# A change to a kernel

A Trainium2 kernel in raw Bass. Each change is traced through the code before it is run; then its result is given, and at the end why.

## The inputs

From the reference program:

~~~python
D_MODEL = 1024
BATCH = 1
SEQ = 512
DEPTH = 1
EPS = 1e-6
SSM_EXPAND = 2
D_INNER = SSM_EXPAND * D_MODEL
SSM_HEAD_DIM = 64
N_SSM_HEADS = D_INNER // SSM_HEAD_DIM
N_SSM_GROUPS = 4
D_STATE = 128
SSM_CONV = 4
SSM_CHUNK = 128
CONV_DIM = D_INNER + 2 * N_SSM_GROUPS * D_STATE
D_SC = D_MODEL
SC_CONV = 3
N_ATT_HEADS = 16
ATT_HEAD_DIM = 64
ATT_V_DIM = 64
Q_LORA = 384
KV_LORA = 256
N_IDX_HEADS = 8
D_IDX = 64
TOPK_MAX = 256
Q_BLOCK = 128
ATT_SCALE = ATT_HEAD_DIM ** -0.5
IDX_SCALE = (N_IDX_HEADS * D_IDX) ** -0.5
N_EXPERT_GROUPS = 4
EXPERTS_PER_GROUP = 4
N_EXPERTS = N_EXPERT_GROUPS * EXPERTS_PER_GROUP
D_EXPERT = 512
TOP_K_EXPERTS = 2
SPLIT_SIZES = (D_INNER, CONV_DIM, N_SSM_HEADS,
               D_SC, D_SC, D_SC,
               Q_LORA, KV_LORA, D_IDX, N_IDX_HEADS,
               D_MODEL, D_MODEL, D_MODEL)
SPLIT_POINTS = tuple(int(v) for v in np.cumsum(SPLIT_SIZES)[:-1])
N_IN = int(sum(SPLIT_SIZES))
F32 = jnp.float32
~~~

The reference program's inputs, by name, type and shape:

~~~text
x: float32 [1, 512, 1024]
norm1_g: float32 [1, 1024]
w_in: float32 [1, 1024, 12008]
ssm_conv_w: float32 [1, 4, 3072]
ssm_conv_b: float32 [1, 3072]
ssm_dt_bias: float32 [1, 32]
ssm_a_log: float32 [1, 32]
ssm_d: float32 [1, 32]
ssm_norm_g: float32 [1, 2048]
ssm_w_out: float32 [1, 2048, 1024]
sc_conv_w: float32 [1, 3, 1024]
sc_w_out: float32 [1, 1024, 1024]
att_q_norm_g: float32 [1, 384]
att_kv_norm_g: float32 [1, 256]
idx_k_norm_g: float32 [1, 64]
att_w_uq: float32 [1, 384, 16, 64]
idx_w_q: float32 [1, 384, 8, 64]
att_w_uk: float32 [1, 16, 64, 256]
att_w_uv: float32 [1, 16, 256, 64]
att_w_out: float32 [1, 1024, 1024]
mix_w_out: float32 [1, 1024, 1024]
norm2_g: float32 [1, 1024]
moe_w_group: float32 [1, 1024, 4]
moe_b_group: float32 [1, 4]
moe_w_expert: float32 [1, 1024, 16]
moe_b_expert: float32 [1, 16]
moe_w_gate: float32 [1, 16, 1024, 512]
moe_w_up: float32 [1, 16, 1024, 512]
moe_w_down: float32 [1, 16, 512, 1024]
final_norm_g: float32 [1024]
~~~

## The kernel

This version passes the check below. Parts that the changes do not touch are left out, as marked.

~~~python
from contextlib import ExitStack
import numpy as np
import concourse.bass as bass
from concourse import mybir
F32 = mybir.dt.float32
F32R = mybir.dt.float32r
U32 = mybir.dt.uint32
I32 = mybir.dt.int32
ALU = mybir.AluOpType
ACT = mybir.ActivationFunctionType
AX_X = mybir.AxisListType.X
P = 128
D = 1024
S = 512
KT = D // P
TT = S // P
EPS = 1e-6
D_INNER = 2048
SSM_HEADS = 32
# ... lines 20 to 23 left out
SC_TAPS = 3
Q_LORA = 384
QT = Q_LORA // P
KV_LORA = 256
RT = KV_LORA // P
# ... lines 29 to 48 left out
C_KG = C_QG + QT
C_SC = C_KG + 1
# ... lines 51 to 53 left out
NCOL = C_G2 + KT
# ... lines 55 to 62 left out
class Marks:
    def __init__(self, eng, sem):
        self.eng, self.sem, self.n, self.base = eng, sem, 0, 0
    def mark(self, ins):
        ins.then_inc(self.sem, 1)
        self.n += 1
    def settle(self):
        self.eng.wait_ge(self.sem, self.base + self.n)
    def loop(self, i, per):
        self.before, self.per = self.n, per
        self.base, self.n = i * per + self.n, 0
    def end(self, reps):
        assert self.n == self.per, (self.n, self.per)
        self.base, self.n = 0, self.before + reps * self.per
def build(nc, t, debug=None):
    with ExitStack() as ctx:
# ... lines 79 to 81 left out
        def sem(name):
            if name not in sems:
                sems[name] = ctx.enter_context(nc.semaphore(name))
            return sems[name]
        def over(first, *names):
            with ExitStack() as undo:
                return [undo.enter_context(nc.sbuf_tensor(name or f"under{at}", [P, n], F32R)) for at, (name, n) in enumerate(names, first)]
# ... lines 89 to 94 stand in the diff
        WA = sb("WA", [P, 4096])
        WB = sb("WB", [P, 4096])
        WC = sb("WC", [P, 4096])
        WD = sb("WD", [P, 4096])
        arena = sb("arena", [P, 21504])
        cols = sb("cols", [P, NCOL])
# ... lines 101 to 106 left out
        dt_sb = sb("dt_sb", [P, TT, SSM_HEADS])
        da_sb = sb("da_sb", [P, TT, SSM_HEADS])
        ex_sb = sb("ex_sb", [P, 3, TT, SSM_HEADS])
        psum = [ctx.enter_context(nc.psum_tensor(f"bank{b}", [P, 512], F32)) for b in range(8)]
# ... lines 111 to 125 left out
        cqT, at = part(0, QT, S)
        kvn, at = part(at, TT, KV_LORA)
        kvnT, at = part(at, RT, S)
# ... lines 129 to 134 stand in the diff
        kdup, at = part(at, TT, 2 * D_IDX)
        qiT, at = part(at, 4, S)
        relu, at = part(at, 2, S)
# ... lines 138 to 144 stand in the diff
        assert at <= 21504
        qT = WD[:, 0:1024].rearrange("p (j s) -> p j s", j=2)
        olT = WD[:, 1024:2048].rearrange("p (j s) -> p j s", j=2)
# ... lines 148 to 151 left out
        xsT, at = part(at_local, 6, S)
        conv, at = part(at, 2, S)
        xdt, at = part(at, TT, S)
        xend, at = part(at, 2, S)
        decay, at = part(at, 2, 4, P)
        da_tri, at = part(at, 2, 4, P)
        mix_m, at = part(at, 4, 4, P)
        y, at = part(at, TT, S)
# ... lines 160 to 170 left out
        hH, hL = parts(split_a, 0, KT), parts(split_b, 0, KT)
        ynH, ynL = parts(split_cd, 0, 16), parts(split_e, 0, 16)
        gH, gL = parts(split_cd, 0, KT), parts(split_cd, 4096, KT)
        oH, oL = parts(split_e, 0, KT), parts(split_e, 4096, KT)
        land = [arena[:, a:a + 1024] for a in (at_local + 3072, at_local, at_local + 1024, at_local + 2048)]
        unitH, unitL = ([buf[:, a + j * 1024:a + j * 1024 + 1024] for buf in (unit01, unit23) for a in (0, 2048)] for j in range(2))
# ... lines 177 to 180 left out
        h2, at = part(0, TT, D)
# ... lines 182 to 185 left out
        gath, at = part(at_local, 2, D)
        hgT, at = part(at, 2, KT, P)
        sg, at = part(at, F_EXP)
        hid, at = part(at, F_EXP)
        hidT, at = part(at, FT, P)
        yt, at = part(at, D)
# ... lines 192 to 199 left out
        first, second, chosen, place, ahead, beyond, big = (rsc[:, j, :].rearrange("p (c e) -> p c e", c=TT) for j in (1, 2, 19, 20, 21, 8, 9))
# ... lines 201 to 210 left out
        sc_in = oT[:].rearrange("p k s -> p (k s)")[:, 0:6 * S].rearrange("p (a b c) -> p a b c", a=2, b=3)
        sq = WD[:, 3072:4096]
        wa_kv = WA[:, 0:KT * KVC].rearrange("p (k n) -> p k n", k=KT)
# ... lines 214 to 220 stand in the diff
        rstd2 = small[:, 20:32]
        m8 = small[:, 32:40]
# ... lines 223 to 232 left out
        def _(sp):
            sp.dma_start(x_sb, t["x"].rearrange("t p d -> p t d")).then_inc(sem("x_loaded"), 16)
            sp.dma_start(cols[:], t["cols"]).then_inc(sem("params_loaded"), 16)
            sp.dma_start(rows[:], t["rows"].broadcast_to([P, NROW])).then_inc(sem("params_loaded"), 16)
            sp.dma_start(WA[:, 0:KT * KVC], t["w_kv"]).then_inc(sem("w_kv_loaded"), 16)
# ... lines 238 to 250 stand in the diff
                sp.dma_start(WC[:, 0:1280], t["w_qk"][hg]).then_inc(sem("w_qk_loaded"), 16)
                if not first:
                    sp.wait_ge(sem("head_done"), hg * 14)
# ... lines 254 to 259 stand in the diff
                if not first:
                    sp.wait_ge(sem("conv_in"), g * 6 - 2)
                sp.dma_start(WA[:], t["w_ssm_x"][g]).then_inc(sem("w_ssm_x_loaded"), 16)
                if not first:
                    sp.wait_ge(sem("conv_in"), g * 6)
                sp.dma_start(WB[:, 0:2048], t["w_ssm_bc"][g]).then_inc(sem("w_ssm_bc_loaded"), 16)
                if first:
                    sp.wait_ge(sem("head_done"), 14 * TT)
# ... lines 268 to 274 stand in the diff
            def load_unit(U, u):
                sp.dma_start(land[u], t["w_units"][U]).then_inc(sem(f"unit{u}_loaded"), 16)
# ... lines 277 to 279 left out
            load_unit(1, 1)
# ... lines 281 to 300 stand in the diff
            sp.dma_start(WA[:], t["w_gate"][0]).then_inc(sem("w_gate0_loaded"), 16)
            sp.dma_start(WB[:], t["w_up"][0]).then_inc(sem("w_up0_loaded"), 16)
            sp.dma_start(WC[:], t["w_down"][0]).then_inc(sem("w_down0_loaded"), 16)
# ... lines 304 to 312 left out
            sp.sem_inc(sem("e_y_stored"), 16)
            sp.sem_inc(sem("x_y_stored"), 16)
            def reload(T, u):
                sp.wait_ge(sem("e_gate_done"), T + 1)
                sp.dma_start(flat(w_exp[u][0]), t["w_gate"][T + 2]).then_inc(sem(f"w_gate{u}_loaded"), 16)
                sp.wait_ge(sem("e_up_done"), T + 1)
                sp.dma_start(flat(w_exp[u][1]), t["w_up"][T + 2]).then_inc(sem(f"w_up{u}_loaded"), 16)
                sp.wait_ge(sem("e_down_done"), 2 * T + 2)
                sp.dma_start(flat(w_exp[u][2]), t["w_down"][T + 2]).then_inc(sem(f"w_down{u}_loaded"), 16)
# ... lines 322 to 346 left out
            if debug:
                debug(sp, sem, dict(oT=oT, ynT=ynT, x2=x2, hT=hT, cqT=cqT, kvn=kvn, kvnT=kvnT, kidxT=kidxT, bias=bias, gatedT=gatedT, dt_sb=dt_sb, ex_sb=ex_sb))
        @block.gpsimd
        def _(pool):
# ... lines 351 to 357 left out
            pool.memset(sc_u, 0.0).then_inc(sem("ones_ready"), 1)
# ... lines 359 to 364 left out
            pool.affine_select(out=bias[:, 0:P], in_=bias[:, 0:P], compare_op=ALU.is_ge, fill=-BIG, base=0,
# ... lines 366 to 373 stand in the diff
                pool.affine_select(out=dg, in_=dg, compare_op=ALU.is_ge, fill=UNSEEN, base=0,
                                   pattern=[[-1, P]], channel_multiplier=1).then_inc(sem("score_hidden"), 1)
# ... lines 376 to 406 stand in the diff
                        pool.wait_ge(sem("conv_in"), g * 6 + 1)
# ... lines 408 to 414 left out
                for c in range(TT):
                    if c < TT - 1:
# ... lines 417 to 419 left out
                        ex = ex_sb[:, 1, c, bass.ds(g * GH, GH)].unsqueeze(2).to_broadcast([P, GH, HEAD])
                        pool.tensor_tensor(heads(xend[:, c % 2]), heads(xdt[:, c]), ex, ALU.mult).then_inc(sem("xend_ready"), 1)
# ... lines 422 to 443 stand in the diff
            pool.wait_ge(sem("h2_stored"), 16)
            for T in range(EXPERTS + 1):
                if T >= 2:
                    pool.wait_ge(sem("e_hg_turned"), T - 1)
                pool.indirect_dma_start(out=gath[:, T % 2, :], out_offset=None, in_=h2_dram,
                                        in_offset=bass.IndirectOffsetOnAxis(ap=token_of[:, T:T + 1], axis=0)
                                        ).then_inc(sem(f"e_hg{T % 2}_loaded"), 16)
            pool.wait_ge(sem("e_hg_turned"), EXPERTS + 1)
            pool.sem_inc(sem("place_ready"), 1)
            n_extra = pool.value_load(extra_of[0:1, 7:8], min_val=0, max_val=EXTRA)
            with pool.Fori(0, EXTRA) as x:
                with pool.If(x < n_extra):
                    pool.wait_ge(sem("x_hg_turned"), x + 1)
                    pool.tensor_tensor(r16, r16, r16, ALU.add)
                    pool.tensor_copy(place_now[:], token_of[:, bass.ds(x + EXPERTS, 1)]).then_inc(sem("place_ready"), 1)
# ... lines 459 to 465 left out
            for c in range(TT):
                if c >= 2:
                    pool.wait_ge(sem("rows_added"), 2 * c - 2)
                for m in range(2):
                    pool.indirect_dma_start(out=pick[:, c % 2, m, :], out_offset=None, in_=y_dram,
                                            in_offset=bass.IndirectOffsetOnAxis(ap=slot_of[:, m, c:c + 1], axis=0)
                                            ).then_inc(sem(f"rows{c % 2}_loaded"), 16)
# ... lines 473 to 475 left out
        def _(pe):
# ... lines 477 to 483 left out
            for n, (w, cn, ready) in enumerate((
                    (wa_kv, KVC, "w_kv_loaded"), (wb_q, Q_LORA, "w_q_loaded"), (wc_dt, SSM_HEADS, "w_dt_loaded"))):
                pe.wait_ge(sem(ready), 16)
# ... lines 487 to 499 stand in the diff
                b = 4 + j % 4
                if j >= 4:
                    pe.wait_ge(sem("latents_taken"), j - 3)
                for c in range(TT):
                    src = (qraw[:, c, j * P:(j + 1) * P] if j < QT else
                           kvn[:, c, (j - QT) * P:(j - QT + 1) * P] if j < QT + RT else kdup[:, c, :])
                    ins = pe.transpose(psum[b][:, c * P:(c + 1) * P], src, ident[:])
                ins.then_inc(sem("latents_turned"), 1)
# ... lines 508 to 514 stand in the diff
            pe.wait_ge(sem("latents_taken"), QT + RT + 1)
# ... lines 516 to 521 left out
            for b in range(1, TT):
                for h in range(IDX_HEADS):
                    if n >= 2:
                        pe.wait_ge(sem("dots_taken"), n - 1)
                    half = slice(64 * (h % 2), 64 * (h % 2) + 64)
                    pe.matmul(psum[6 + n % 2][:, 0:(b + 1) * P], qiT[half, h // 2, b * P:(b + 1) * P],
# ... lines 528 to 541 stand in the diff
                def head(k):
# ... lines 543 to 553 left out
                def out_heads(b):
# ... lines 555 to 557 left out
                    bank = head(10 + b)
# ... lines 559 to 564 left out
                for j in range(2):
                    bank = head(j)
# ... lines 567 to 570 left out
                for h in range(HQ):
                    for r in range(RT):
                        bank = head(2 + h * RT + r)
# ... lines 574 to 622 left out
            def scan_group(g):
# ... lines 624 to 627 left out
                def gate_z(c):
                    bank = pair("z", c)
# ... lines 630 to 677 left out
            with pe.Fori(1, GROUPS) as g:
# ... lines 679 to 717 stand in the diff
            for b in range(8):
# ... lines 719 to 789 left out
        def _(act):
            act.wait_ge(sem("params_loaded"), 32)
            for k in range(KT):
                act.wait_ge(sem("x_turned"), k + 1)
                act.activation(hT[:, k, :], psum[k][:], ACT.Copy, scale=cols[:, C_G1 + k:C_G1 + k + 1]).then_inc(sem("hT_ready"), 1)
            for c in range(TT):
                act.wait_ge(sem("kq_projected"), c + 1)
                act.activation(kvraw[:, c, :], psum[c][:, 0:KVC], ACT.Copy).then_inc(sem("kv_taken"), 1)
# ... lines 798 to 806 stand in the diff
                if j < QT:
                    ins = act.activation(cqT[:, j, :], src, ACT.Copy, scale=cols[:, C_QG + j:C_QG + j + 1])
                elif j < QT + RT:
                    ins = act.activation(kvnT[:, j - QT, :], src, ACT.Copy)
                else:
# ... lines 812 to 818 stand in the diff
            n = 0
            for b in range(1, TT):
                for h in range(IDX_HEADS):
                    act.wait_ge(sem("dots_ready"), n + 1)
                    if n >= 2:
# ... lines 824 to 840 stand in the diff
                def take_head(k):
# ... lines 842 to 859 left out
                for s in range(19):
                    if s < 16:
                        act.wait_ge(sem("max_ready"), hg * 16 + s + 1)
# ... lines 863 to 868 stand in the diff
                        take_head(10 + s // 4 - 2)
                take_head(13)
            act.sem_inc(sem("btok_ready"), 1)
            act.sem_inc(sem("pair_taken"), 2)
            act.sem_inc(sem("conv_ready"), 2)
            act.wait_ge(sem("olat_taken"), 8 * TT + 2)
            def take_conv(g):
                for j in range(6):
                    act.wait_ge(sem("conv_out"), g * 6 + j + 1)
                    act.activation(xsT[:, j, :], conv[:, j % 2], ACT.Silu,
                                   bias=cols[:, bass.ds(C_CONV + TAPS + g * 30 + j * 5, 1)]).then_inc(sem("conv_ready"), 1)
            def take_pair(g, first, end):
                for k in range(first, end):
                    kind, c = PAIR[k]
                    bank = psum[6 + k % 2][:]
# ... lines 884 to 893 left out
            def take_scan(g):
                take_pair(g, 4, 6)
                act.wait_ge(sem("b_turned"), g + 1)
                act.activation(b_tok, psum[4][:], ACT.Copy).then_inc(sem("btok_ready"), 1)
# ... lines 898 to 900 left out
            with act.Fori(1, GROUPS) as g:
# ... lines 902 to 912 stand in the diff
            def gate(q, used, first=False):
                act.wait_ge(sem("unit_used"), used)
# ... lines 915 to 953 stand in the diff
            act.wait_ge(sem("rt_in"), 1)
            act.activation(rsc[:, 2, 0:16], rsc[:, 1, 0:16], ACT.Exp).then_inc(sem("rt_exp"), 1)
            act.wait_ge(sem("rt_in"), 2)
            act.activation(rsc[:, 10, 0:4], rsc[:, 10, 0:4], ACT.Exp).then_inc(sem("rt_exp"), 1)
            def expert_tile(T, pre):
# ... lines 959 to 962 left out
                act.activation(hidT.rearrange("p f j -> p (f j)"), psum[4][:], ACT.Copy).then_inc(sem(pre + "hidT_ready"), 1)
                for half in range(2):
# ... lines 965 to 967 left out
                    act.activation(yt[:, half * 512:(half + 1) * 512], psum[5 + half][:], ACT.Copy).then_inc(sem(pre + "y_taken"), 1)
            act.wait_ge(sem("planned"), 1)
            for pre in ("e_", "x_"):
                act.sem_inc(sem(pre + "sg_ready"), 1)
                act.sem_inc(sem(pre + "hidT_ready"), 1)
                act.sem_inc(sem(pre + "y_taken"), 2)
# ... lines 974 to 981 left out
        def _(dve):
            own = Marks(dve, sem("dve_own"))
# ... lines 984 to 987 left out
            dve.tensor_scalar(ms, ms, 1.0 / D, EPS, ALU.mult, ALU.add).then_inc(sem("ms_ready"), 1)
# ... lines 989 to 991 left out
            dve.wait_ge(sem("kv_taken"), TT)
# ... lines 993 to 1004 left out
            own.mark(dve.tensor_scalar(ms2[:, 4:8], ms2[:, 4:8], 1.0 / KV_LORA, EPS, ALU.mult, ALU.add))
            dve.tensor_scalar(ms2[:, 8:12], ms2[:, 8:12], 1.0 / D_IDX, EPS, ALU.mult, ALU.add).then_inc(sem("ms_ready"), 1)
            own.settle()
# ... lines 1008 to 1014 stand in the diff
            dve.tensor_tensor(da_sb[:], da_sb[:], dt_sb[:], ALU.max).then_inc(sem("dtabs_ready"), 1)
# ... lines 1016 to 1048 left out
            dve.scalar_tensor_tensor(out=da_sb[:], in0=dt_sb[:], scalar=-1.0, in1=ea, op0=ALU.mult, op1=ALU.mult).then_inc(sem("da_ready"), 1)
# ... lines 1050 to 1064 left out
            for b in range(1, TT):
                sc = bias[:, BIAS_AT[b]:BIAS_AT[b] + (b + 1) * P]
                dve.wait_ge(sem("score_hidden"), b)
                for r in range(TOPK // 8):
                    own.mark(dve.max(m8, sc))
                    own.settle()
# ... lines 1071 to 1078 stand in the diff
            with dve.Fori(0, TT) as hg:
                def largest(s):
# ... lines 1081 to 1112 left out
            with dve.Fori(0, GROUPS) as g:
                own.loop(i=g, per=6 * 3 + 2 * TT + 3 + 2)
                for j in range(6):
                    w = [cols[:, bass.ds(C_CONV + k + g * 30 + j * 5, 1)] for k in range(TAPS)]
                    a, src = conv[:, j % 2], psum[j][:]
# ... lines 1118 to 1175 left out
            def low_parts(dst, high, src, kn, at_split):
                for k in range(kn):
                    dve.wait_ge(sem("split_high"), at_split + k + 1)
# ... lines 1179 to 1185 stand in the diff
            low_parts(gL, gH, gatedT, KT, 16)
            low_parts(oL, oH, oT, KT, 16 + KT)
# ... lines 1188 to 1194 stand in the diff
                    own.settle()
                    m = mergedT[:, bass.ds(n, 1), :].rearrange("p o s -> p (o s)")
# ... lines 1197 to 1206 left out
            def mean_squares(name):
# ... lines 1208 to 1210 left out
                dve.tensor_scalar(ms, ms, 1.0 / D, EPS, ALU.mult, ALU.add).then_inc(sem(name), 1)
# ... lines 1212 to 1327 left out
            for c in range(TT):
                dve.wait_ge(sem(f"rows{c % 2}_loaded"), 32 * (c // 2) + 32)
# ... lines 1330 to 1345 left out
def tile_k(w, n=None):
    k, n = w.shape
    return np.ascontiguousarray(w.reshape(k // P, P, n).transpose(1, 0, 2).reshape(P, -1))
def layout(i):
    g = {k: np.asarray(v)[0] for k, v in i.items() if k not in ("x", "final_norm_g")}
    w_in = g["w_in"]
# ... lines 1352 to 1367 stand in the diff
    a["w_uv"] = g["att_w_uv"].reshape(4, HQ, RT, P, HEAD).transpose(0, 3, 1, 2, 4).reshape(4, P, -1)
    xs_, b_, c_ = xbc[:, :2048], xbc[:, 2048:2560], xbc[:, 2560:]
    a["w_ssm_x"] = np.stack([tile_k(xs_[:, 512 * q:512 * q + 512]) for q in range(GROUPS)])
# ... lines 1371 to 1378 stand in the diff
    a["w_router"] = tile_k(np.concatenate([g["moe_w_group"], g["moe_w_expert"]], 1))
    for n in ("gate", "up"):
# ... lines 1381 to 1406 left out
~~~

## The check

Each version is built for the chip and then run in the instruction-level simulator with its race detector on. The run must end, and the outputs must be finite and agree with the reference within bounds. A version can fail by a data race, a semaphore race, a deadlock, NaN or inf, wrong values, a read of memory that it has not written, or a refusal by the build. The simulator fills memory that was never written with NaN and refuses most reads of bytes that still belong to an earlier tile. The race detector takes semaphore waits and drains, with what follows from them, as order. Queue order serves between TensorE's matmuls and transposes, except in the row-tile case below; on another engine it does not order a compute instruction's write after an earlier compute instruction's read, whatever the distance. It also counts as data races, when nothing orders them, two engines on one PSUM bank and 32-partition quadrant, reads included; two matmuls from different row tiles of one tiling mode into one bank and quadrant; and two Pool instructions in which different Q7 cores both read or both write the same 16 partitions, the cores being counted from each operand's start partition. A wait on an engine's compute instruction covers its earlier compute instructions. Most reads of SBUF or PSUM bytes last written under another tensor's name are refused, padding included.

## Change 1, to the kernel above

~~~diff
--- before.py
+++ after.py
@@ -89,6 +89,7 @@
         unit01, _, split_a, split_b, split_cd, unit23, _, split_e = over(
             0, ("unit01", 4096), (None, 8192), ("split_a", 4096), ("split_b", 4096), ("split_cd", 8192),
             ("unit23", 4096), (None, 8192), ("split_e", 8192))
+        _, sc_unit01, _, sc_unit2 = over(8, (None, 7 * 4096 + 5376), ("sc_unit01", 4096), (None, 7970), ("sc_unit2", 2048))
         hT = sb("hT", [P, KT, S])
         gatedT = sb("gatedT", [P, KT, S])
         oT = sb("oT", [P, KT, S])
@@ -129,6 +130,7 @@
         kidxT, at = part(at, S)
         bias, at_att = part(at, P * (1 + 2 + 3 + 4))
         BIAS_AT = [0, P, 3 * P, 6 * P]
+        assert at_att == 5376
         x_sb, at = part(at_att, TT, D)
         kvraw, at = part(at, TT, KVC)
         qraw, at = part(at, TT, Q_LORA)
@@ -138,7 +140,7 @@
         sc_u, at = part(at, S + SC_TAPS - 1)
         sc_v, at = part(at, S)
         sc_w, at = part(at, S)
-        assert at <= 21504
+        assert at == 5376 + 4096 + 7970
         qlatT, at = part(at_att, HQ * RT, S)
         probs, at = part(at, RING, S)
         PT, at = part(at, 2, TT, HQ * P)
@@ -214,7 +216,9 @@
         wb_q = WB[:, 0:KT * Q_LORA].rearrange("p (k n) -> p k n", k=KT)
         wc_dt = WC[:, 0:KT * SSM_HEADS].rearrange("p (k n) -> p k n", k=KT)
         wd_idx = WD[:, 0:QT * 512].rearrange("p (k n) -> p k n", k=QT)
-        w_sc = [w[:, 0:KT * 3 * P].rearrange("p (k j n) -> p k j n", k=KT, j=3) for w in (WA, WB)]
+        sc_land = [WC[:, 1792:2816], WC[:, 2816:3840], WD[:, 2048:3072]]
+        sc_high, sc_low = ([sc_unit01[:, a:a + 1024] for a in (j * 1024, 2048 + j * 1024)] + [sc_unit2[:, j * 1024:j * 1024 + 1024]] for j in range(2))
+        SCU = 3 * KT
         ms = small[:, 0:4]
         rstd = small[:, 4:8]
         ms2 = small[:, 8:20]
@@ -238,13 +242,13 @@
             sp.dma_start(WB[:, 0:KT * Q_LORA], t["w_q"]).then_inc(sem("w_q_loaded"), 16)
             sp.dma_start(WC[:, 0:KT * SSM_HEADS], t["w_dt"]).then_inc(sem("w_dt_loaded"), 16)
             sp.dma_start(WD[:, 0:QT * 512], t["w_idx"]).then_inc(sem("w_idx_loaded"), 16)
-            for u in range(2):
-                sp.wait_ge(sem("kq_projected"), TT * (u + 1))
-                sp.dma_start([WA, WB][u][:, 0:KT * 3 * P], t["w_sc"][u]).then_inc(sem(f"w_sc{u}_loaded"), 16)
-            with sp.Fori(1, KT // 2) as i:
-                for u in range(2):
-                    sp.wait_ge(sem("sc_projected"), i * 6 - 6 + 3 * (u + 1))
-                    sp.dma_start([WA, WB][u][:, 0:KT * 3 * P], t["w_sc"][2 * i + u]).then_inc(sem(f"w_sc{u}_loaded"), 16)
+            for u in range(3):
+                sp.dma_start(sc_land[u], t["w_sc"][u]).then_inc(sem(f"unit{u}_loaded"), 16)
+            def load_sc(T):
+                for u in range(3):
+                    sp.wait_ge(sem("unit_low"), 3 * T + (u - 2))
+                    sp.dma_start(sc_land[u], t["w_sc"][3 * T + u]).then_inc(sem(f"unit{u}_loaded"), 16)
+            load_sc(1)
             def load_heads(hg, first=False):
                 if not first:
                     sp.wait_ge(sem("head_done"), hg * 14 - 4)
@@ -254,6 +258,8 @@
                 sp.dma_start(WC[:, 1280:1792], t["w_uv"][hg]).then_inc(sem("w_uv_loaded"), 16)
             sp.wait_ge(sem("kq_projected"), 3 * TT)
             load_heads(0, first=True)
+            with sp.Fori(2, KT) as T:
+                load_sc(T)
             with sp.Fori(1, TT) as hg:
                 load_heads(hg)
             def load_group(g, first=False):
@@ -268,7 +274,7 @@
                 else:
                     sp.wait_ge(sem("pair_done"), g * 16 - 20 + PAIR.index(("z", TT - 1)) + 1)
                 sp.dma_start(WC[:], t["w_z"][g]).then_inc(sem("w_z_loaded"), 16)
-            sp.wait_ge(sem("sc_projected"), 3 * KT)
+            sp.wait_ge(sem("unit_used"), SCU)
             load_group(0, first=True)
             with sp.Fori(1, GROUPS) as g:
                 load_group(g)
@@ -281,20 +287,20 @@
             load_unit(2, 2)
             with sp.Fori(1, KT) as n:
                 for u in range(3):
-                    sp.wait_ge(sem("unit_low"), n * 3 + u - 2)
+                    sp.wait_ge(sem("unit_low"), n * 3 + (SCU + u - 2))
                     load_unit(3 * n + u, u)
             for u in range(4):
                 if u < 3:
-                    sp.wait_ge(sem("unit_low"), 3 * KT + u - 2)
+                    sp.wait_ge(sem("unit_low"), SCU + 3 * KT + u - 2)
                 load_unit(3 * KT + u, u)
             sp.wait_ge(sem("split_low"), 32)
             sp.dma_start(flat(w_mix[0]), t["w_mix"][0]).then_inc(sem("w_mix_loaded"), 16)
             sp.dma_start(flat(w_mix[1]), t["w_mix"][1]).then_inc(sem("w_mix_loaded"), 16)
             with sp.Fori(1, KT) as n:
                 for u in range(4):
-                    sp.wait_ge(sem("unit_low"), n * 4 + 3 * KT + u - 3)
+                    sp.wait_ge(sem("unit_low"), n * 4 + (SCU + 3 * KT + u - 3))
                     load_unit(4 * n + 3 * KT + u, u)
-            sp.wait_ge(sem("unit_used"), 7 * KT)
+            sp.wait_ge(sem("unit_used"), SCU + 7 * KT)
             sp.dma_start(x2, t["x"].rearrange("t p d -> p t d")).then_inc(sem("x_loaded"), 16)
             sp.dma_start(WD[:, 0:KT * (EG + EXPERTS)], t["w_router"]).then_inc(sem("w_router_loaded"), 16)
             sp.dma_start(final_g, t["final_g"].broadcast_to([P, D])).then_inc(sem("final_g_loaded"), 16)
@@ -366,41 +372,56 @@
                                pattern=[[-1, P]], channel_multiplier=1).then_inc(sem("consts_ready"), 1)
             pool.wait_ge(sem("ms_ready"), 1)
             pool.tensor_tensor(rstd, ms, powm[:, 0:4], ALU.pow).then_inc(sem("rstd_ready"), 1)
+            for u in range(2):
+                pool.sem_inc(sem(f"sc_gated{u}"), 1)
+            def split_h(first, end, at=0):
+                for k in range(first, end):
+                    pool.wait_ge(sem("h_high"), at + k + 1)
+                    pool.tensor_tensor(hL[:, k, :], hT[:, k, :], hH[:, k, :].bitcast(F32), ALU.subtract).then_inc(sem("h_low"), 1)
+            def unit_low(U, low, high, src):
+                pool.wait_ge(sem("unit_high"), U + 1)
+                pool.tensor_tensor(low, src, high.bitcast(F32), ALU.subtract).then_inc(sem("unit_low"), 1)
+            def sc_units(T):
+                for u in range(3):
+                    unit_low(3 * T + u, sc_low[u], sc_high[u], sc_land[u])
+            split_h(0, 3)
             pool.wait_ge(sem("ms_ready"), 2)
             pool.tensor_tensor(rstd2, ms2, powm[:, 0:12], ALU.pow).then_inc(sem("rstd_ready"), 1)
+            split_h(3, KT)
+            sc_units(0)
+            sc_units(1)
             for b in range(1, TT):
                 pool.wait_ge(sem("score_ready"), b)
                 dg = bias[:, BIAS_AT[b] + b * P:BIAS_AT[b] + (b + 1) * P]
                 pool.affine_select(out=dg, in_=dg, compare_op=ALU.is_ge, fill=UNSEEN, base=0,
                                    pattern=[[-1, P]], channel_multiplier=1).then_inc(sem("score_hidden"), 1)
             own = Marks(pool, sem("pool_sc"))
-            for u in range(2):
-                pool.sem_inc(sem(f"sc_gated{u}"), 1)
-            with pool.Fori(0, KT // 2) as i:
-                own.loop(i, 2 * 7)
-                for u in range(2):
-                    b, c, x = (sc_in[:, u, j, :] for j in range(3))
-                    w = [cols[:, bass.ds(C_SC + (2 * i + u) * SC_TAPS + k, 1)].to_broadcast([P, S]) for k in range(SC_TAPS)]
-                    pool.wait_ge(sem(f"sc_in{u}"), i * 3 + 6)
-                    own.mark(pool.tensor_tensor(sc_u[:, SC_TAPS - 1:], c, x, ALU.mult))
-                    own.settle()
-                    own.mark(pool.tensor_tensor(sc_v, sc_u[:, 2:2 + S], w[2], ALU.mult))
-                    own.mark(pool.tensor_tensor(sc_w, sc_u[:, 1:1 + S], w[1], ALU.mult))
-                    own.settle()
-                    own.mark(pool.tensor_tensor(sc_v, sc_v, sc_w, ALU.add))
-                    own.settle()
-                    own.mark(pool.tensor_tensor(sc_w, sc_u[:, 0:S], w[0], ALU.mult))
-                    own.settle()
-                    own.mark(pool.tensor_tensor(sc_v, sc_v, sc_w, ALU.add))
-                    own.settle()
-                    own.mark(pool.tensor_tensor(sc_w, sc_v, b, ALU.mult))
-                    own.settle()
-                    pool.tensor_copy(gatedT[:, 2 * i + u, :], sc_w).then_inc(sem(f"sc_gated{u}"), 1)
-                own.end(KT // 2)
-            def split_h(first, end):
-                for k in range(first, end):
-                    pool.wait_ge(sem("h_high"), k + 1)
-                    pool.tensor_tensor(hL[:, k, :], hT[:, k, :], hH[:, k, :].bitcast(F32), ALU.subtract).then_inc(sem("h_low"), 1)
+            def sc_tile(T, i, u):
+                b, c, x = (sc_in[:, u, j, :] for j in range(3))
+                w = [cols[:, bass.ds(C_SC + T * SC_TAPS + k, 1)].to_broadcast([P, S]) for k in range(SC_TAPS)]
+                pool.wait_ge(sem(f"sc_in{u}"), i * 3 + 6)
+                own.mark(pool.tensor_tensor(sc_u[:, SC_TAPS - 1:], c, x, ALU.mult))
+                own.settle()
+                own.mark(pool.tensor_tensor(sc_v, sc_u[:, 2:2 + S], w[2], ALU.mult))
+                own.mark(pool.tensor_tensor(sc_w, sc_u[:, 1:1 + S], w[1], ALU.mult))
+                own.settle()
+                own.mark(pool.tensor_tensor(sc_v, sc_v, sc_w, ALU.add))
+                own.settle()
+                own.mark(pool.tensor_tensor(sc_w, sc_u[:, 0:S], w[0], ALU.mult))
+                own.settle()
+                own.mark(pool.tensor_tensor(sc_v, sc_v, sc_w, ALU.add))
+                own.settle()
+                pool.tensor_tensor(gatedT[:, bass.ds(T, 1), :].rearrange("p o s -> p (o s)"), sc_v, b, ALU.mult).then_inc(sem(f"sc_gated{u}"), 1)
+                pool.wait_ge(sem(f"sc_gated{u}"), i + 2)
+            sc_tile(0, 0, 0)
+            with pool.Fori(0, KT // 2 - 1) as i:
+                own.loop(i, 2 * 6)
+                sc_units(2 * i + 2)
+                sc_tile(2 * i + 1, i, 1)
+                sc_units(2 * i + 3)
+                sc_tile(2 * i + 2, i + 1, 0)
+                own.end(KT // 2 - 1)
+            sc_tile(KT - 1, KT // 2 - 1, 1)
             def scan_group(g, last=False):
                 def triangle(k):
                     if k < 2:
@@ -422,22 +443,21 @@
                         triangle(2 * c + 2)
                         triangle(2 * c + 3)
                 if last:
-                    split_h(0, 4)
+                    split_h(0, 4, at=KT)
                 pool.wait_ge(sem("yms_ready"), g + 1)
                 pool.tensor_tensor(r16, m16, powm[:, 0:4], ALU.pow).then_inc(sem("yrstd_ready"), 1)
             with pool.Fori(0, GROUPS - 1) as g:
                 scan_group(g)
             scan_group(GROUPS - 1, last=True)
-            split_h(4, KT)
-            def unit_low(U, u):
-                pool.wait_ge(sem("unit_high"), U + 1)
-                pool.tensor_tensor(unitL[u], land[u], unitH[u].bitcast(F32), ALU.subtract).then_inc(sem("unit_low"), 1)
+            split_h(4, KT, at=KT)
+            def merge_unit(U, u):
+                unit_low(U, unitL[u], unitH[u], land[u])
             with pool.Fori(0, KT) as n:
                 for u in range(3):
-                    unit_low(3 * n + u, u)
+                    merge_unit(3 * n + (SCU + u), u)
             with pool.Fori(0, KT) as n:
                 for u in range(4):
-                    unit_low(4 * n + (3 * KT + u), u)
+                    merge_unit(4 * n + (SCU + 3 * KT + u), u)
             pool.wait_ge(sem("ms_ready"), 3)
             pool.tensor_tensor(rstd, ms, powm[:, 0:4], ALU.pow).then_inc(sem("rstd_ready"), 1)
             pool.wait_ge(sem("planned"), 1)
@@ -487,13 +507,30 @@
                 if n == 0:
                     pe.wait_ge(sem("hT_ready"), KT)
                 for c in range(TT):
-                    b = (n * TT + c) % 8
+                    b = n * TT + c if n < 2 else 3
                     if n == 2:
-                        pe.wait_ge(sem("kv_taken"), c + 1)
+                        pe.wait_ge(sem("kv_taken"), TT)
                     for k in range(KT):
-                        ins = pe.matmul(psum[b][:, 0:cn], hT[:, k, c * P:(c + 1) * P], w[:, k, :],
+                        at_col = c * cn if n == 2 else 0
+                        ins = pe.matmul(psum[b][:, at_col:at_col + cn], hT[:, k, c * P:(c + 1) * P], w[:, k, :],
                                         start=k == 0, stop=k == KT - 1)
                     ins.then_inc(sem("kq_projected"), 1)
+            def products(bank, weights, acts, first=True, last=True, ready=None):
+                (wh, wl), (high, low) = weights, acts
+                for k in range(KT):
+                    if ready:
+                        pe.wait_ge(sem(ready[0]), ready[1] + k + 1)
+                    w = slice(k * P, (k + 1) * P)
+                    pe.matmul(bank, wh[:, w], high[:, k, :], start=first and k == 0, stop=False)
+                    pe.matmul(bank, wh[:, w], low[:, k, :], start=False, stop=False)
+                    ins = pe.matmul(bank, wl[:, w], high[:, k, :], start=False, stop=last and k == KT - 1)
+                ins.then_inc(sem("unit_used"), 1)
+            def sc_tile(T, i, u, ready=None):
+                for j in range(3):
+                    pe.wait_ge(sem("unit_low"), 3 * T + j + 1)
+                    pe.wait_ge(sem(f"sc_in{u}"), i * 3 + j + 1)
+                    products(psum[3 * u + j][:], (sc_high[j], sc_low[j]), (hH, hL), ready=ready)
+            sc_tile(0, 0, 0, ready=("h_low", 0))
             pe.wait_ge(sem("latents_scaled"), 3)
             pe.wait_ge(sem("q_taken"), TT)
             for j in range(QT + RT + 1):
@@ -508,7 +545,7 @@
             pe.wait_ge(sem("da_ready"), 1)
             for c in range(TT):
                 for j, m in enumerate((tri_le, tri_gt, ones)):
-                    ins = pe.matmul(psum[0][:, (j * TT + c) * SSM_HEADS:(j * TT + c + 1) * SSM_HEADS], m[:], da_sb[:, c, :],
+                    ins = pe.matmul(psum[3][:, (j * TT + c) * SSM_HEADS:(j * TT + c + 1) * SSM_HEADS], m[:], da_sb[:, c, :],
                                     start=True, stop=True)
             ins.then_inc(sem("sums_ready"), 1)
             pe.wait_ge(sem("w_idx_loaded"), 16)
@@ -528,14 +565,10 @@
                               kidxT[half, 0:(b + 1) * P], start=True, stop=True).then_inc(sem("dots_ready"), 1)
                     n += 1
             pe.wait_ge(sem("sums_taken"), 1)
-            with pe.Fori(0, KT // 2) as i:
-                for u in range(2):
-                    pe.wait_ge(sem(f"w_sc{u}_loaded"), i * 16 + 16)
-                    for j in range(3):
-                        pe.wait_ge(sem(f"sc_in{u}"), i * 3 + j + 1)
-                        for k in range(KT):
-                            ins = pe.matmul(psum[3 * u + j][:], w_sc[u][:, k, j, :], hT[:, k, :], start=k == 0, stop=k == KT - 1)
-                        ins.then_inc(sem("sc_projected"), 1)
+            with pe.Fori(0, KT // 2 - 1) as i:
+                sc_tile(2 * i + 1, i, 1)
+                sc_tile(2 * i + 2, i + 1, 0)
+            sc_tile(KT - 1, KT // 2 - 1, 1)
             for u in range(2):
                 pe.wait_ge(sem(f"sc_in{u}"), 3 + 3 * KT // 2)
             with pe.Fori(0, TT) as hg:
@@ -679,39 +712,31 @@
                 project_group(g)
                 turn_y(g)
                 scan_group(g)
-            def products(bank, u, high, low, first=True, last=True, ready=None):
-                for k in range(KT):
-                    if ready:
-                        pe.wait_ge(sem(ready[0]), ready[1] + k + 1)
-                    w = slice(k * P, (k + 1) * P)
-                    pe.matmul(bank, unitH[u][:, w], high[:, k, :], start=first and k == 0, stop=False)
-                    pe.matmul(bank, unitH[u][:, w], low[:, k, :], start=False, stop=False)
-                    ins = pe.matmul(bank, unitL[u][:, w], high[:, k, :], start=False, stop=last and k == KT - 1)
-                ins.then_inc(sem("unit_used"), 1)
+            units = list(zip(unitH, unitL))
             def branch_a(n):
-                pe.wait_ge(sem("unit_low"), 3 * n + 2)
-                products(psum[1][:], 1, ynH[:, 0:KT], ynL[:, 0:KT], last=False, ready=("split_low", 0))
-                pe.wait_ge(sem("unit_low"), 3 * n + 3)
-                products(psum[1][:], 2, ynH[:, KT:], ynL[:, KT:], first=False, ready=("split_low", KT))
+                pe.wait_ge(sem("unit_low"), 3 * n + (SCU + 2))
+                products(psum[1][:], units[1], (ynH[:, 0:KT], ynL[:, 0:KT]), last=False, ready=("split_low", 0))
+                pe.wait_ge(sem("unit_low"), 3 * n + (SCU + 3))
+                products(psum[1][:], units[2], (ynH[:, KT:], ynL[:, KT:]), first=False, ready=("split_low", KT))
             pe.wait_ge(sem("diag_taken"), 4 * GROUPS + 2)
-            pe.wait_ge(sem("unit_low"), 1)
-            products(psum[0][:], 0, hH, hL, ready=("h_low", 0))
+            pe.wait_ge(sem("unit_low"), SCU + 1)
+            products(psum[0][:], units[0], (hH, hL), ready=("h_low", KT))
             turn_y(GROUPS)
             with pe.Fori(0, KT - 1) as n:
                 branch_a(n)
                 pe.wait_ge(sem("gate_taken"), n + 1)
-                pe.wait_ge(sem("unit_low"), 3 * n + 4)
-                products(psum[0][:], 0, hH, hL)
+                pe.wait_ge(sem("unit_low"), 3 * n + (SCU + 4))
+                products(psum[0][:], units[0], (hH, hL))
                 pe.wait_ge(sem("merged"), n + 1)
             branch_a(KT - 1)
             with pe.Fori(0, KT) as n:
-                for j, (high, low, at_split) in enumerate(((gH, gL, 16), (oH, oL, 24))):
+                for j, (acts, at_split) in enumerate((((gH, gL), 16), ((oH, oL), 24))):
                     pe.wait_ge(sem("gate_taken"), 2 * n + (KT + j))
-                    pe.wait_ge(sem("unit_low"), 4 * n + (3 * KT + 2 * j + 1))
-                    products(psum[0][:], 2 * j, hH, hL)
+                    pe.wait_ge(sem("unit_low"), 4 * n + (SCU + 3 * KT + 2 * j + 1))
+                    products(psum[0][:], units[2 * j], (hH, hL))
                     pe.wait_ge(sem("merged"), 2 * n + (KT + j))
-                    pe.wait_ge(sem("unit_low"), 4 * n + (3 * KT + 2 * j + 2))
-                    products(psum[1][:], 2 * j + 1, high, low, ready=("split_low", at_split))
+                    pe.wait_ge(sem("unit_low"), 4 * n + (SCU + 3 * KT + 2 * j + 2))
+                    products(psum[1][:], units[2 * j + 1], acts, ready=("split_low", at_split))
             pe.wait_ge(sem("w_mix_loaded"), 32)
             pe.wait_ge(sem("pair_taken"), 16 * GROUPS + 2)
             pe.wait_ge(sem("merged"), 3 * KT)
@@ -798,9 +823,30 @@
             for c in range(TT):
                 act.wait_ge(sem("kq_projected"), TT + c + 1)
                 act.activation(qraw[:, c, :], psum[4 + c][:, 0:Q_LORA], ACT.Copy).then_inc(sem("q_taken"), 1)
+            def split_h():
+                for k in range(KT):
+                    act.activation(hH[:, k, :], hT[:, k, :], ACT.Copy).then_inc(sem("h_high"), 1)
+            def unit_high(loads, u, high, src):
+                act.wait_ge(sem(f"unit{u}_loaded"), loads * 16)
+                act.activation(high, src, ACT.Copy).then_inc(sem("unit_high"), 1)
+            act.wait_ge(sem("kq_projected"), 2 * TT)
+            split_h()
+            for u in range(3):
+                unit_high(1, u, sc_high[u], sc_land[u])
             act.wait_ge(sem("dtabs_ready"), 1)
             act.activation(da_sb[:], da_sb[:], ACT.Exp, scale=-1.0).then_inc(sem("dtexp_ready"), 1)
             act.activation(rows[:, R_ALOG:R_ALOG + SSM_HEADS], rows[:, R_ALOG:R_ALOG + SSM_HEADS], ACT.Exp).then_inc(sem("dtexp_ready"), 1)
+            for u in range(2):
+                act.sem_inc(sem(f"sc_in{u}"), 3)
+            def sc_tile(T, i, u, more=True):
+                for j in range(3):
+                    act.wait_ge(sem("unit_used"), 3 * T + j + 1)
+                    if more:
+                        unit_high(T + 2, j, sc_high[j], sc_land[j])
+                    if j == 0:
+                        act.wait_ge(sem(f"sc_gated{u}"), i + 1)
+                    act.activation(sc_in[:, u, j, :], psum[3 * u + j][:], ACT.Copy).then_inc(sem(f"sc_in{u}"), 1)
+            sc_tile(0, 0, 0)
             for j in range(QT + RT + 1):
                 act.wait_ge(sem("latents_turned"), j + 1)
                 src = psum[4 + j % 4][:]
@@ -812,7 +858,7 @@
                     ins = act.activation(kidxT, src, ACT.Copy, scale=cols[:, C_KG:C_KG + 1])
                 ins.then_inc(sem("latents_taken"), 1)
             act.wait_ge(sem("sums_ready"), 1)
-            act.activation(ex_sb[:].rearrange("p a c h -> p (a c h)"), psum[0][:, 0:3 * TT * SSM_HEADS], ACT.Exp).then_inc(sem("sums_taken"), 1)
+            act.activation(ex_sb[:].rearrange("p a c h -> p (a c h)"), psum[3][:, 0:3 * TT * SSM_HEADS], ACT.Exp).then_inc(sem("sums_taken"), 1)
             for j in range(IDX_HEADS // 2):
                 act.wait_ge(sem("qi_projected"), j + 1)
                 act.activation(qiT[:, j, :], psum[4 + j][:], ACT.Copy).then_inc(sem("qi_ready"), 1)
@@ -824,17 +870,11 @@
                         act.wait_ge(sem("score_added"), n - 1)
                     act.activation(relu[:, n % 2, 0:(b + 1) * P], psum[6 + n % 2][:, 0:(b + 1) * P], ACT.Relu).then_inc(sem("dots_taken"), 1)
                     n += 1
-            for u in range(2):
-                act.sem_inc(sem(f"sc_in{u}"), 3)
-            with act.Fori(0, KT // 2) as i:
-                for u in range(2):
-                    act.wait_ge(sem(f"sc_gated{u}"), i + 1)
-                    for j in range(3):
-                        act.wait_ge(sem("sc_projected"), i * 6 + 3 * u + j + 1)
-                        act.activation(sc_in[:, u, j, :], psum[3 * u + j][:], ACT.Copy).then_inc(sem(f"sc_in{u}"), 1)
+            with act.Fori(0, KT // 2 - 1) as i:
+                sc_tile(2 * i + 1, i, 1)
+                sc_tile(2 * i + 2, i + 1, 0)
+            sc_tile(KT - 1, KT // 2 - 1, 1, more=False)
             act.wait_ge(sem("bias_ready"), TT - 1)
-            for u in range(2):
-                act.wait_ge(sem(f"sc_gated{u}"), KT // 2 + 1)
             act.sem_inc(sem("head_taken"), 2)
             act.sem_inc(sem("turned_taken"), 2)
             with act.Fori(0, TT) as hg:
@@ -863,6 +903,9 @@
                         pr = probs[:, s % RING, 0:(s // HQ + 1) * P]
                         act.activation(pr, pr, ACT.Exp, bias=nmax[:, s % RING:s % RING + 1], scale=ATT_SCALE,
                                        accum_out=psums[:, s % RING:s % RING + 1]).then_inc(sem("exp_done"), 1)
+                    if s == 3:
+                        for u in range(2):
+                            act.wait_ge(sem(f"sc_gated{u}"), KT // 2 + 1)
                     if s >= 3:
                         take_turned(s - 3)
                     if s % 4 == 1 and s > 8:
@@ -902,11 +945,10 @@
                 take_conv(g)
                 take_pair(g, 0, 4)
                 take_scan(g)
-            def unit_high(U, u, used):
+            def merge_high(loads, u, used):
                 if used is not None:
                     act.wait_ge(sem("unit_used"), used)
-                act.wait_ge(sem(f"unit{u}_loaded"), (U + 1) * 16)
-                act.activation(unitH[u], land[u], ACT.Copy).then_inc(sem("unit_high"), 1)
+                unit_high(loads + (KT if u < 3 else 0), u, unitH[u], land[u])
             def high_parts(dst, src, first, end):
                 for k in range(first, end):
                     act.activation(dst[:, k, :], src[:, k, :], ACT.Copy).then_inc(sem("split_high"), 1)
@@ -915,39 +957,38 @@
                 if not first:
                     act.wait_ge(sem("merged"), q)
                 act.activation(sig, psum[0][:], ACT.Sigmoid).then_inc(sem("gate_taken"), 1)
-            for k in range(KT):
-                act.activation(hH[:, k, :], hT[:, k, :], ACT.Copy).then_inc(sem("h_high"), 1)
-            act.wait_ge(sem("h_low"), KT // 2)
-            unit_high(0, 0, None)
-            act.wait_ge(sem("h_low"), KT)
-            unit_high(0, 1, None)
+            split_h()
+            act.wait_ge(sem("h_low"), KT + KT // 2)
+            merge_high(1, 0, None)
+            act.wait_ge(sem("h_low"), 2 * KT)
+            merge_high(1, 1, None)
             high_parts(ynH, ynT, 0, 8)
             take_pair(GROUPS, 0, 4)
             act.wait_ge(sem("pair_taken"), 16 * GROUPS + 2)
             high_parts(ynH, ynT, 8, 16)
             act.wait_ge(sem("split_low"), 4)
-            unit_high(0, 2, None)
-            gate(0, 1, first=True)
+            merge_high(1, 2, None)
+            gate(0, SCU + 1, first=True)
             with act.Fori(0, KT - 1) as n:
                 for u in range(3):
-                    unit_high(n + 1, u, 3 * n + u + 1)
-                gate(n + 1, 3 * n + 4)
+                    merge_high(n + 2, u, 3 * n + (SCU + u + 1))
+                gate(n + 1, 3 * n + (SCU + 4))
             for u in range(4):
                 if u == 2:
-                    act.wait_ge(sem("unit_used"), 3 * KT)
+                    act.wait_ge(sem("unit_used"), SCU + 3 * KT)
                     high_parts(gH, gatedT, 0, KT)
                 if u < 3:
-                    unit_high(KT, u, 3 * KT + u - 2)
+                    merge_high(KT + 1, u, SCU + 3 * KT + u - 2)
                 else:
-                    unit_high(0, u, None)
+                    merge_high(1, u, None)
             high_parts(oH, oT, 0, KT)
             with act.Fori(0, KT - 1) as n:
                 for j in range(2):
-                    gate(2 * n + (KT + j), 4 * n + (3 * KT + 2 * j + 1))
+                    gate(2 * n + (KT + j), 4 * n + (SCU + 3 * KT + 2 * j + 1))
                     for u in (2 * j, 2 * j + 1):
-                        unit_high(n + 1 + (KT if u < 3 else 0), u, 4 * n + (3 * KT + u + 1))
+                        merge_high(n + (KT + 2 if u < 3 else 2), u, 4 * n + (SCU + 3 * KT + u + 1))
             for j in range(2):
-                gate(3 * KT - 2 + j, 7 * KT - 3 + 2 * j)
+                gate(3 * KT - 2 + j, SCU + 7 * KT - 3 + 2 * j)
             for k in range(KT):
                 act.wait_ge(sem("h2_turned"), k + 1)
                 act.activation(h2T[:, k, :], psum[k][:], ACT.Copy, scale=cols[:, C_G2 + k:C_G2 + k + 1]).then_inc(sem("h2T_ready"), 1)
@@ -1006,9 +1047,9 @@
             dve.tensor_scalar(ms2[:, 8:12], ms2[:, 8:12], 1.0 / D_IDX, EPS, ALU.mult, ALU.add).then_inc(sem("ms_ready"), 1)
             own.settle()
             dtb = rows[:, R_DTB:R_DTB + SSM_HEADS]
-            for c in range(TT):
-                dve.wait_ge(sem("kq_projected"), 2 * TT + c + 1)
-                own.mark(dve.tensor_tensor(dt_sb[:, c, :], psum[c][:, 0:SSM_HEADS], dtb, ALU.add))
+            dve.wait_ge(sem("kq_projected"), 3 * TT)
+            own.mark(dve.tensor_tensor(dt_sb[:], psum[3][:, 0:TT * SSM_HEADS].rearrange("p (c h) -> p c h", c=TT),
+                                       dtb.unsqueeze(1).to_broadcast([P, TT, SSM_HEADS]), ALU.add))
             own.settle()
             own.mark(dve.tensor_scalar(da_sb[:], dt_sb[:], -1.0, None, ALU.mult))
             own.settle()
@@ -1071,8 +1112,6 @@
                     own.mark(dve.match_replace(sc, m8, sc, TAKEN))
                     own.settle()
                 dve.tensor_scalar(sc, sc, 0.5 * (UNSEEN + TAKEN), -BIG, ALU.is_gt, ALU.mult).then_inc(sem("bias_ready"), 1)
-            for u in range(2):
-                dve.wait_ge(sem(f"sc_gated{u}"), KT // 2 + 1)
             dve.wait_ge(sem("consts_ready"), 4)
             dve.sem_inc(sem("logits_taken"), 2)
             dve.sem_inc(sem("olat_taken"), 2)
@@ -1179,7 +1218,7 @@
                     dve.tensor_tensor(dst[:, k, :], src[:, k, :], high[:, k, :].bitcast(F32), ALU.subtract).then_inc(sem("split_low"), 1)
             low_parts(ynL, ynH, ynT, 16, 0)
             with dve.Fori(0, KT) as n:
-                dve.wait_ge(sem("unit_used"), 3 * n + 3)
+                dve.wait_ge(sem("unit_used"), 3 * n + (SCU + 3))
                 dve.wait_ge(sem("gate_taken"), n + 1)
                 dve.memset(waited, 0.0)
                 dve.tensor_tensor(mergedT[:, bass.ds(n, 1), :].rearrange("p o s -> p (o s)"), psum[1][:], sig, ALU.mult).then_inc(sem("merged"), 1)
@@ -1188,7 +1227,7 @@
             with dve.Fori(0, KT) as n:
                 own.loop(n, 2)
                 for j in range(2):
-                    dve.wait_ge(sem("unit_used"), 4 * n + (3 * KT + 2 * j + 2))
+                    dve.wait_ge(sem("unit_used"), 4 * n + (SCU + 3 * KT + 2 * j + 2))
                     dve.wait_ge(sem("gate_taken"), 2 * n + (KT + j + 1))
                     dve.memset(waited, 0.0)
                     own.mark(dve.tensor_tensor(sig, psum[1][:], sig, ALU.mult))
@@ -1352,16 +1391,15 @@
     sizes = [2048, 3072, 32, 1024, 1024, 1024, 384, 256, 64, 8, 1024, 1024, 1024]
     at = np.cumsum([0] + sizes)
     z, xbc, dt, sb_, sc_, sx_, cq, ckv, kix, wix, ga, gb, gc = (w_in[:, at[j]:at[j + 1]] for j in range(len(sizes)))
-    def pair3(ws):
-        return np.stack([np.stack([w[:, j * P:(j + 1) * P] for w in ws], 1).reshape(KT, P, 3, P).transpose(1, 0, 2, 3).reshape(P, -1)
-                         for j in range(KT)])
+    def unit(w, row, n):
+        return tile_k(w[row * D:row * D + D, n * P:(n + 1) * P])
     a = {}
     a["x"] = np.asarray(i["x"]).reshape(TT, P, D)
     a["w_kv"] = tile_k(w_in[:, at[7]:at[10]])
     a["w_q"] = tile_k(cq)
     a["w_dt"] = tile_k(dt)
     a["w_idx"] = tile_k(g["idx_w_q"].reshape(Q_LORA, -1))
-    a["w_sc"] = pair3([sb_, sc_, sx_])
+    a["w_sc"] = np.stack([unit(w, 0, n) for n in range(KT) for w in (sb_, sc_, sx_)])
     uq = g["att_w_uq"].reshape(Q_LORA, -1)
     uk = g["att_w_uk"].reshape(4, 2, 2, HEAD, KV_LORA).transpose(0, 2, 3, 1, 4).reshape(4, P, -1)
     a["w_qk"] = np.stack([np.concatenate([tile_k(uq[:, j * 256:(j + 1) * 256]), uk[j]], 1) for j in range(4)])
@@ -1371,8 +1409,6 @@
     a["w_ssm_bc"] = np.stack([tile_k(np.concatenate([b_[:, P * q:P * q + P], c_[:, P * q:P * q + P]], 1)) for q in range(GROUPS)])
     a["w_z"] = np.stack([tile_k(z[:, 512 * q:512 * q + 512]) for q in range(GROUPS)])
     outs = np.concatenate([g["ssm_w_out"], g["sc_w_out"], g["att_w_out"]], 0)
-    def unit(w, row, n):
-        return tile_k(w[row * D:row * D + D, n * P:(n + 1) * P])
     a["w_units"] = np.stack([u for n in range(KT) for u in (unit(ga, 0, n), unit(outs, 0, n), unit(outs, 1, n))] +
                             [u for n in range(KT) for u in (unit(gb, 0, n), unit(outs, 2, n), unit(gc, 0, n), unit(outs, 3, n))])
     a["w_mix"] = np.stack([tile_k(g["mix_w_out"][:, 512 * j:512 * j + 512]) for j in range(2)])
~~~

### Trace

1. Hunks in order.
   - `over(8, ...)` adds alias names `sc_unit01` (4096) and `sc_unit2` (2048). Two asserts pin the layout.
   - `w_sc` views go; `sc_land` (WC 1792:3840, WD 2048:3072), `sc_high`, `sc_low` and `SCU`=24 come.
   - SP: three initial unit loads, `load_sc(1)`, a loop over T=2..7; merge waits shift by 24.
   - Pool: early `split_h`, `sc_units`, a new `sc_tile` of six marks; the second split uses `at=KT`.
   - PE: the dt projection goes to bank 3 at columns c*32; `products` moves up; sums go to bank 3; tile 0 runs early.
   - ACT: early split, units, `sc_tile`; the `sc_gated` wait moves to s==3.
   - DVE: one dt add; its `sc_gated` waits go.
   - Host: `w_sc` becomes 24 units.

2. Do the aliases lie where the comments of size imply? Before the arena come hT, gatedT, oT, WA, WB, WC, WD, 7*4096. The parts give 1536+1024+1024+512+1280 = 5376, so that assert holds. KVC is 256+64+8 = 328, and x_sb is 4096. Then 1312+1536+512+2048+1024+514+512+512 = 7970, so the second holds too. `sc_unit01` covers exactly x_sb. 7970*4 = 31880 bytes is not a multiple of 32; rounding up moves `sc_unit2` to 17448, still above `sc_w` and ending at 19496 < 21504. Generated names are under8 and under10, distinct from under1 and under6.

3. Is x_sb dead when ACT writes `sc_high`? ACT first does `act.wait_ge(sem("kq_projected"), 2 * TT)`; PE reached that after `hT_ready` KT, which follows every transpose of x_sb. hH lies in WA and hL in WB; w_kv and w_q are read by the first eight groups, which the same wait covers. ACT reads hT that it wrote itself: the wait passes through PE's wait on `hT_ready`, so it is ordered.

4. Landing buffers: w_dt uses WC 0:256, heads use WC 0:1792, w_idx uses WD 0:1536, and sq is WD 3072:4096. None meets `sc_land`. qT and olT stop at WD 2048. Users in lines 148 to 151 are left out.

5. PSUM bank 3: PE waits for `kv_taken` TT before the first dt write, so ACT's reads of banks 0 to 3 are over. Four groups use disjoint columns, each finished before the next starts; per the Trainium skill's PSUM page a start clears bits, not data, so earlier columns stay. DVE reads after 3*TT. Sums overwrite bank 3 only after `da_ready`, which depends on that DVE read. T=1 writes banks 3 to 5 after `sums_taken`. Banks 4 and 5 hold qi results, which dots need in `qiT` first; the exact wait is in lines left out. The DVE add has one PSUM input and a stride-0 [P,4,32] rows input, which is legal.

6. Startup deadlock? ACT needs PE 2*TT, then issues h_high 1..8 and unit_high 1..3. Pool does `split_h(0, 3)`, then `ms_ready` 2, which needs q_taken, already issued by ACT before its split. Pool then finishes h_low 8 and unit_low 3. SP `load_sc(1)` waits 1, 2, 3. PE tile 0 produces unit_used 1..3. ACT waits `dtabs_ready`; DVE needs only kq_projected 12, before tile 0 on PE. ACT then waits unit0_loaded 32, supplied by SP. Pool `sc_units(1)` receives unit_high 4..6. No cycle appears.

7. Middle trip, i=1. PE T=3 waits unit_low 10..12 and sc_in1 4..6 (3 initial plus T=1). Pool's `sc_units(3)` came at the end of i=0. ACT on T=3 waits unit_used 10..12, then unit loads 5*16; SP T=4 waits unit_low 10..12. `sc_gated1` ≥2 was met by tile 1. T=4: PE needs unit_low 13, from Pool `sc_units(4)` at the head of its i=1, which needs ACT's unit_high 13 from T=3. That is met.

8. Last trip: i=2 handles T=5 and 6, with ACT on T=6 using load 8, the final unit. T=7 uses i=3: sc_in1 10..12 equals 3+9. Its ACT form has `more=False`. Final sc_in is 3+12 = 15, the value PE waits for. unit_high, unit_low and unit_used each end at 24.

9. Buffer reuse: `sc_high[j]` is overwritten after unit_used 3T+j+1, and PE had waited for Pool's read through unit_low. The landing slot is reloaded after unit_low, which follows ACT's read through unit_high. No two loads of one `unit{u}_loaded` are in flight, because unit_high consumed the previous 16.

10. Pool marks: 1+2+1+1+1 = 6 per tile, 12 per trip. `loop` takes before=6, base i*12+6; `end(3)` gives 42, and tile 7 goes on from there. The final multiply reads sc_v and b; `wait_ge(sc_gated, i + 2)` closes it before the next tile writes sc_v. ACT refills sc_in only after `sc_gated` ≥ i+1. The zero columns of sc_u were set before unit_low, on which sc_in0 6 depends, so the read is ordered.

11. What did the removed waits guard? Pool's last tile may still read sc_in (in oT), sc_u, sc_v and sc_w when the heads start. qlatT is 5376:9472, exactly `sc_unit01`, which PE's last product finished. DVE's probs start at 9472 and reach sc_u at 15904 only for RING≥13; RING is left out. PT follows probs and could overlap, but ACT waits for both `sc_gated` at KT//2+1 before `take_turned(0)`. `take_head(10)` and later come past s==3 too, so oT writes are covered if they are those, as the names indicate. DVE's own relu reads are covered through score_ready, Pool's tiles and sc_in 15. gatedT reaches DVE only through split_high on ACT.

12. Group loads: WA and WB are reloaded after `unit_used` 24, the last reader of hH and hL. The second split counts h_high and h_low from 8; ACT's waits 12 and 16 and PE's ("h_low", 8) match. hT is untouched until then.

13. Merge counts: load count 1+KT = 9 for u<3 and 1 for u=3; phase two starts at KT+1+KT = 17 against 8+8+1. In the loop n=0 gives 18 and 2. unit_low SCU+1 is the first merge unit, SP's n=1 u=0 wait is 25, and gate 0 waits 25. The end is 24+56 = 80. All agree.

14. Values: unit order (sb, sc, sx) for each n matches 3*T+j and the b, c, x order. `unit(w, 0, n)` is tiled with k*128 columns, as `wh[:, w]` reads it; `unit` is defined before its use. The three-term products leave out only the product of the two low parts. Pool subtracts SBUF operands only.

15. Weighing: no fault is found in counts, banks or aliases. The riskiest change is letting the heads start beside Pool's last tile; ACT's wait at `if s == 3` closes it for PT and oT, with RING and the unseen head code as the remaining doubt. The forecast is a pass.

Verdict before the run: it passes the check (chance of passing: 81 in 100).

### Result

The version passed the check.

## Why change 1 passed

A near version failed with a data race:

~~~text
PsumBankConflict: PSUM bank conflict (core 0): DVE READ(bank3) and the earlier PE WRITE(bank3) both use PSUM bank 3, partitions 0-31, and nothing orders them: the earlier instruction is PE instruction #121 and engine DVE is only synchronized with PE instructions through #104.
Prior Instruction I-1161 :  PE Matmult wait:S[kv_taken]>=4 out=[dt.float32@bank3_set+96:[[512, 128], [1, 32]]] in=[dt.float32@WC_set:[[4096, 128], [1, 32]], dt.float32@hT_set+384:[[4096, 128], [1, 128]]] start_tensor_calc=True stop_tensor_calc=False tile_size=(128, 128) tile_position=(0, 0) 
[cut]
~~~

From that version to this one:

~~~diff
--- before.py
+++ after.py
@@ -373,4 +373,6 @@
             pool.wait_ge(sem("ms_ready"), 1)
             pool.tensor_tensor(rstd, ms, powm[:, 0:4], ALU.pow).then_inc(sem("rstd_ready"), 1)
+            for u in range(2):
+                pool.sem_inc(sem(f"sc_gated{u}"), 1)
             def split_h(first, end, at=0):
                 for k in range(first, end):
@@ -395,6 +397,4 @@
                                    pattern=[[-1, P]], channel_multiplier=1).then_inc(sem("score_hidden"), 1)
             own = Marks(pool, sem("pool_sc"))
-            for u in range(2):
-                pool.sem_inc(sem(f"sc_gated{u}"), 1)
             def sc_tile(T, i, u):
                 b, c, x = (sc_in[:, u, j, :] for j in range(3))
@@ -1048,7 +1048,7 @@
             own.settle()
             dtb = rows[:, R_DTB:R_DTB + SSM_HEADS]
-            for c in range(TT):
-                dve.wait_ge(sem("kq_projected"), 2 * TT + c + 1)
-                own.mark(dve.tensor_tensor(dt_sb[:, c, :], psum[3][:, c * SSM_HEADS:(c + 1) * SSM_HEADS], dtb, ALU.add))
+            dve.wait_ge(sem("kq_projected"), 3 * TT)
+            own.mark(dve.tensor_tensor(dt_sb[:], psum[3][:, 0:TT * SSM_HEADS].rearrange("p (c h) -> p c h", c=TT),
+                                       dtb.unsqueeze(1).to_broadcast([P, TT, SSM_HEADS]), ALU.add))
             own.settle()
             own.mark(dve.tensor_scalar(da_sb[:], dt_sb[:], -1.0, None, ALU.mult))
~~~

The dt projection could most easily have broken. In the kernel above, `(n * TT + c) % 8` gives the four dt groups banks 0 to 3, and DVE reads `psum[c]` after `2 * TT + c + 1`. PE is then already writing another bank. The change puts all four groups in bank 3, at columns `c * cn`.

The near version kept the per-c wait and read bank 3 after each one. Its message has DVE reading bank 3 against PE #121, at `bank3_set+96`. That is column 3*32 with `start_tensor_calc=True`, the first matmul of group c=3. DVE is synchronized only through #104. At eight matmuls a group, #104 ends c=0, so the read is likely the first one. The near version differs in one more place, which this message does not concern: Pool raised `sc_gated` only after its `score_ready` loop, while ACT's first `sc_tile` waits for it before the latents are taken, so a deadlock would likely have followed.

This version has one `dve.wait_ge(sem("kq_projected"), 3 * TT)` and then one add over all 128 columns. No dt matmul remains. On the other side, PE waits for `kv_taken` at `TT` before its first dt write, and the sums reuse bank 3 only after `da_ready`.

The rule is that two engines may not be unordered on one bank and quadrant, even at disjoint columns. The message reports such an unordered pair on bank 3, partitions 0-31; that disjoint columns do not help is stated by the Trainium skill's PSUM page, which also reports error 1004 and wrong data. A chip run of the near version: not run.

The trace in hindsight. The forecast was right. Step 5 decided it: it puts DVE's bank 3 read after `3 * TT` and the sums after `da_ready`. It did not say that a per-group wait would collide with the later groups. Step 6 left out ACT's first wait on `sc_gated0`, which Pool's early `sem_inc` meets.

Step 7 is false in saying `sc_units(3)` came "at the end of i=0": `sc_tile(2 * i + 2, i + 1, 0)` follows it there. Its counts hold.

Step 2's rounding to 32 bytes is a guess. Step 5 left the qi wait to unseen lines. Step 11 rested on the unseen RING and head code, and step 12 on unseen lines for hT. The pass settles, for the simulator, the doubts about aliases, heads and bank 4 and 5 reuse.

To carry over. When outputs that had a PSUM bank each are packed into one bank, check that the reader on another engine waits for the last matmul into that bank, not only for the group whose columns it reads, or that the later matmuls into that bank wait for its read.
